# A change to a kernel

A Trainium2 kernel in raw Bass for eight cores. Each change is traced through the code before it is run; then its result is given, and at the end why.

## The inputs

From the reference program:

~~~python
D_MODEL = 1024
BATCH = 16
SEQ = 2048
DEPTH = 1
N_MOD = 9
D_FF = 2816
EPS = 1e-6
ATT_GROUPS = ((128, 1), (512, 4), (2048, 16))
ATT_HEADS_PER_GROUP = 4
ATT_HEADS = ATT_HEADS_PER_GROUP * len(ATT_GROUPS)
ATT_HEAD_DIM = 64
ATT_WIDTH = ATT_HEADS * ATT_HEAD_DIM
ATT_OUT_WIDTH = ATT_HEADS_PER_GROUP * ATT_HEAD_DIM
ALIBI_MAX = 8.0
GLA_HEADS = 4
GLA_KEY_DIM = D_MODEL // 2
GLA_VAL_DIM = D_MODEL
GLA_DK = GLA_KEY_DIM // GLA_HEADS
GLA_DV = GLA_VAL_DIM // GLA_HEADS
GLA_GATE_RANK = 16
GLA_TAU = 16.0
GLA_CHUNK = 64
IN_SPLITS = (ATT_WIDTH, ATT_WIDTH, ATT_WIDTH, GLA_KEY_DIM, GLA_KEY_DIM, GLA_VAL_DIM, GLA_VAL_DIM, GLA_GATE_RANK, D_MODEL, D_MODEL)
IN_WIDTH = sum(IN_SPLITS)
kernel_name = 'hybrid_dilated_attn_gla_macaron_adaln'
def setup_inputs(seed: int = 0) -> dict:
    key = jax.random.key(seed)
    ks = jax.random.split(key, 22)
    f32 = jnp.float32
    def nrm(k, shape, fan_in, scale=1.0):
        return jax.random.normal(k, shape, f32) * (scale * fan_in ** -0.5)
    def gain(k, shape):
        return 1.0 + 0.05 * jax.random.normal(k, shape, f32)
    return {
        'x': jax.random.normal(ks[0], (BATCH, SEQ, D_MODEL), f32),
        'c': jax.random.normal(ks[1], (BATCH, D_MODEL), f32),
        'w_mod': nrm(ks[2], (DEPTH, D_MODEL, N_MOD * D_MODEL), D_MODEL, 0.2),
        'b_mod': 0.01 * jax.random.normal(ks[3], (DEPTH, N_MOD * D_MODEL), f32),
        'g_ffn1': gain(ks[4], (DEPTH, D_MODEL)),
        'ffn1_w1': nrm(ks[5], (DEPTH, D_MODEL, D_FF), D_MODEL),
        'ffn1_w3': nrm(ks[6], (DEPTH, D_MODEL, D_FF), D_MODEL),
        'ffn1_w2': nrm(ks[7], (DEPTH, D_FF, D_MODEL), D_FF),
        'g_mix': gain(ks[8], (DEPTH, D_MODEL)),
        'w_in': nrm(ks[9], (DEPTH, D_MODEL, IN_WIDTH), D_MODEL),
        'q_norm_g': gain(ks[10], (DEPTH, ATT_HEAD_DIM)),
        'k_norm_g': gain(ks[11], (DEPTH, ATT_HEAD_DIM)),
        'gla_gate_up': nrm(ks[12], (DEPTH, GLA_GATE_RANK, GLA_KEY_DIM), GLA_GATE_RANK),
        'gla_gate_bias': 0.1 * jax.random.normal(ks[13], (DEPTH, GLA_KEY_DIM), f32),
        'gla_out_norm_g': gain(ks[14], (DEPTH, GLA_DV)),
        'w_branch_att': nrm(ks[15], (DEPTH, ATT_OUT_WIDTH, D_MODEL), ATT_OUT_WIDTH),
        'w_branch_gla': nrm(ks[16], (DEPTH, GLA_VAL_DIM, D_MODEL), GLA_VAL_DIM),
        'w_out': nrm(ks[17], (DEPTH, D_MODEL, D_MODEL), D_MODEL),
        'g_ffn2': gain(ks[18], (DEPTH, D_MODEL)),
        'ffn2_w1': nrm(ks[19], (DEPTH, D_MODEL, D_FF), D_MODEL),
        'ffn2_w3': nrm(ks[20], (DEPTH, D_MODEL, D_FF), D_MODEL),
        'ffn2_w2': nrm(ks[21], (DEPTH, D_FF, D_MODEL), D_FF),
    }
~~~

## The kernel

This version passes the check below. Parts that the changes do not touch are left out, as marked.

~~~python
import math
from contextlib import ExitStack
import numpy as np
import concourse.bass as bass
import concourse.mybir as mybir
from concourse.bass_utils import run_bass_kernel_spmd
F32 = mybir.dt.float32
BF16 = mybir.dt.bfloat16
AF = mybir.ActivationFunctionType
ALU = mybir.AluOpType
P = 128
S = 2048
D = 1024
DC = 8
NTS = 4
TS = 512
FF = 2816
FC = 22
NB = 2
# ... lines 20 to 23 left out
IN_W = 7440
SLOPES = [2.0 ** (-8.0 * (i + 1) / 12.0) for i in range(12)]
C_ID, C_STEP, C_CAUS = 0, 128, 512
# ... lines 27 to 35 stand in the diff
        self.dcount = {}
        self.group_slots = set()
    def _deps(self, reads, writes):
        deps = set()
        for k in reads:
            t = self.lastw.get(k)
            if t is not None:
                deps.add(t)
        for k in writes:
            t = self.lastw.get(k)
            if t is not None:
                deps.add(t)
            deps.update(self.readers.get(k, ()))
        return deps
    def _commit(self, i, reads, writes):
        for k in reads:
            self.readers.setdefault(k, set()).add(i)
        for k in writes:
            self.lastw[k] = i
            self.readers[k] = set()
# ... lines 56 to 62 stand in the diff
        i = len(self.ops)
        self.dcount[slot] = self.dcount.get(slot, 0) + 1
# ... lines 65 to 71 stand in the diff
        for k in old_keys:
            t = self.lastw.get(k)
            if t is not None:
                toks.add(t)
            toks.update(self.readers.get(k, ()))
        for k in new_keys:
            self.lastw[k] = None
            self.readers[k] = set(toks)
    @staticmethod
    def _cost(it):
        name, kw = it["fn"]
# ... lines 83 to 86 left out
        e = it["eng"]
        if it["dma"] is not None:
# ... lines 89 to 92 left out
        if e == "act":
            return 0.2 + n * 0.83e-3 + (0.19 if kw.get("accum_out") is not None else 0.0)
        if e == "dve":
            if name == "tensor_tensor_scan":
                return 0.12 + n * 2.15e-3
            if kw.get("in1") is not None and kw["out"].ap[-1][0] != 1:
# ... lines 99 to 102 left out
        if name == "tensor_tensor":
            return 0.1 + n * 2.2e-3
        if name == "tensor_scalar":
# ... lines 106 to 112 stand in the diff
        lastpe = None
        for i, it in enumerate(ops):
            if it["eng"] == "pe" and lastpe is not None and ops[units[lastpe][-1]]["key"] == it["key"]:
                units[lastpe].append(i)
                unit_of[i] = lastpe
            else:
                unit_of[i] = len(units)
                units.append([i])
                if it["eng"] == "pe":
                    lastpe = unit_of[i]
        nu = len(units)
        udeps = []
        for k, u_ in enumerate(units):
            d = set()
            for i in u_:
                d.update(unit_of[j] for j in ops[i]["deps"])
            d.discard(k)
            udeps.append(d)
        for k, u_ in enumerate(units):
            for d in udeps[k]:
                assert units[d][0] < u_[-1]
        eng = [ops[u_[0]]["eng"] for u_ in units]
        cost = [sum(self._cost(ops[i]) for i in u_) for u_ in units]
        tab = [None] * nu
        for k, u_ in enumerate(units):
            it = ops[u_[0]]
            if it["eng"] == "act" and it["fn"][0] == "activation":
                tab[k] = self.TAB.get(it["fn"][1]["func"].name)
        bl = [0.0] * nu
        succ = [[] for _ in range(nu)]
        for k in range(nu):
            for d in udeps[k]:
# ... lines 145 to 150 stand in the diff
        cur = None
        bw = 0.0
        seq = {e: [] for e in self.ENG}
        left = nu
        while left:
            best = None
            for e in self.ENG:
                q = queue[e]
                bk = None
                for pos in range(min(self.LOOK[e], len(q))):
                    k = q[pos]
                    st = free[e]
                    ok = True
                    for d in udeps[k]:
                        t = done[d]
                        if t is None:
                            ok = False
                            break
                        if t > st:
# ... lines 170 to 183 stand in the diff
            it = ops[units[k][0]]
            if it["dma"] is not None:
                n = 4.0
                for s in it["fn"][1]["out"].shape:
                    n *= s
                bw = max(bw, st) + n / 230e3
# ... lines 190 to 201 stand in the diff
                place[i] = n
        sig = [False] * len(ops)
        waits = {}
        for e in self.ENG:
            seen = {}
            for i in order[e]:
                need = {}
                for d in ops[i]["deps"]:
                    o = ops[d]
                    if o["dma"] is not None:
                        s, v = ("d", o["dma"][0]), o["dma"][1]
                    else:
                        if o["eng"] == e:
                            assert place[d] < place[i]
                            if e in ("pe", "sp"):
                                continue
                        s, v = ("e", o["eng"]), place[d]
# ... lines 219 to 236 left out
        def run(e, eng):
            for i in order[e]:
                it = ops[i]
                for s, v in waits[i]:
                    if s[0] == "e":
                        eng.wait_ge(sems[s[1]], count[(s[1], v)])
                    else:
                        eng.wait_ge(dsems[s[1]], 16 * (self.dcount[s[1]] if s[1] in self.group_slots else v))
                r = getattr(eng, it["fn"][0])(**it["fn"][1])
                if it["dma"] is not None:
                    r.then_inc(dsems[it["dma"][0]], 16)
                elif sig[i]:
                    r.then_inc(sems[e], 1)
            if e == "sp":
                for slot in final_waits:
                    if self.dcount.get(slot, 0):
                        eng.wait_ge(dsems[slot], 16 * self.dcount[slot])
        @block.tensor
        def _(eng):
            run("pe", eng)
        @block.scalar
        def _(eng):
            run("act", eng)
        @block.vector
        def _(eng):
            run("dve", eng)
        @block.gpsimd
        def _(eng):
            run("pool", eng)
        @block.sync
        def _(eng):
            run("sp", eng)
def build_nc(upto=99, dbg=False, nbr=NB):
# ... lines 270 to 291 left out
    def sb(name, shape, dt):
        return es.enter_context(nc.sbuf_tensor(name, list(shape), dt))
    with es:
# ... lines 295 to 297 left out
        NST = 2
        stg = [sb(f"stg{i}", [P, 2048], F32) for i in range(NST)]
        NWB = 4
# ... lines 301 to 319 left out
        Gmod = sb("Gmod", [P, 3, DC, NB], F32)
# ... lines 321 to 324 left out
        sc = sb("sc", [P, 2, TS], BF16)
        gdT = gsh[0:80, 0:512].bitcast(BF16)
        psum = es.enter_context(nc.psum_tensor("ps", [P, 8 * TS], F32))
# ... lines 328 to 360 left out
        on = arena[:, 32 * KB:34 * KB].rearrange("p (c f) -> p c f", c=4)
# ... lines 362 to 368 left out
        PST_KEYS = [("pst", i) for i in range(7)]
# ... lines 370 to 382 left out
        GD_KEYS = [("gd", t) for t in range(NTS)]
        def kc_view(w, c0, ncol):
            return w.rearrange("(kc p) f -> p kc f", p=P)[:, :, c0:c0 + ncol]
# ... lines 386 to 399 stand in the diff
                return t32[i], ("t32", i)
            def tmpL():
                i = 2 + cnt["tL"] % 2
                cnt["tL"] += 1
                return t32[i], ("t32", i)
            def tmp16():
                i = cnt["t16"] % NT16
                cnt["t16"] += 1
                return t16[i], ("t16", i)
            def alt():
                cnt["alt"] += 1
                return "act" if cnt["alt"] % 2 else "dve"
            def copy_op(eng, out, in_, reads, writes):
                if eng == "act":
                    pg.op("act", ("copy", dict(out=out, in_=in_)), reads, writes)
                else:
                    pg.op(eng, ("tensor_copy", dict(out=out, in_=in_)), reads, writes)
            def mm(out, lhsT, rhs, start, stop, reads, writes):
                pg.op("pe", ("matmul", dict(out=out, lhsT=lhsT, rhs=rhs, start=start, stop=stop)),
                      reads, writes)
            W = dict(dma=0, cast=0, stg=list(range(NST)), wb=list(range(NWB)), staged=[], ready={}, n=0, spare=1, ret=True)
            def w_issue(d):
                pcs, ceng = d
                i = W["stg"].pop(0)
                o = 0
                views = []
                for n_, (src, a, b_) in enumerate(pcs):
                    stv = stg[i][:, o:o + a * b_].rearrange("p (a b) -> p a b", a=a)
                    pg.dma(("dma_start", dict(out=stv, in_=src)), f"stg{i}",
                           writes=[("stg", i)] if n_ == 0 else [("stg", i, n_)])
                    views.append((o, a, b_))
                    o += a * b_
                return i, views, o
            def w_cast(d, st):
                pcs, ceng = d
                i, views, n = st
                j = W["wb"].pop(0)
                rd = [("stg", i)] + [("stg", i, n_) for n_ in range(1, len(pcs))]
                if isinstance(ceng, tuple):
# ... lines 439 to 441 left out
                    sv = stg[i][:, 0:n].rearrange("p (a b) -> p a b", a=a)
                    pg.op(ceng[0], ("tensor_tensor", dict(out=wv, in0=sv, in1=mv, op=ALU.mult)),
                          rd + ["Gb"], [("wb", j)])
                else:
                    copy_op(ceng, wbs[j][:, 0:n], stg[i][:, 0:n], rd, [("wb", j)])
                    if len(pcs) > 1:
                        pg.transfer([("wb", j)] + rd, [("stg", i)] + rd[1:])
# ... lines 449 to 482 left out
            def load_to(dst, dkey, src, a, b_, mulrow=None):
# ... lines 484 to 486 left out
                if mulrow is None:
                    pg.op("pool", ("tensor_copy", dict(out=dst, in_=stv)), [("stg", i)], [dkey])
                else:
                    mv = mulrow.unsqueeze(1).to_broadcast([P, a, b_])
                    pg.op("pool", ("tensor_tensor", dict(out=dst, in0=stv, in1=mv, op=ALU.mult)),
                          [("stg", i), "Gb"], [dkey])
                W["stg"].append(i)
            later = []
            def defer(n, fn):
                later.append([n, fn])
            def tick():
                for it in later:
                    it[0] -= 1
                while True:
                    due = [it for it in later if it[0] <= 0]
# ... lines 502 to 505 left out
            def flush():
                while later:
# ... lines 508 to 514 stand in the diff
            def pro(out, in_, key):
                pg.dma(("dma_start", dict(out=out, in_=in_)), "pro", writes=[key], group=True)
            sst = t32[0][:, 0:P]
# ... lines 518 to 525 left out
                pro(sst[119:120, hh * 64:(hh + 1) * 64], k_norm_g.rearrange("(o p) -> o p", o=1), ("small", 9 + hh))
            pro(ident, consts[:, 0:P], "ident")
            pro(cst[:], consts[:, C_STEP:C_STEP + 384], "cst")
# ... lines 529 to 537 stand in the diff
            def load_xt(b, tt):
                pg.dma(("dma_start", dict(out=xt[:, tt % 2, :], in_=x[b, tt * P:(tt + 1) * P, :])), f"xt{tt % 2}",
                       writes=[("xt", tt % 2)])
            for tt in range(4):
                load_x(0, tt)
            mst = []
            for t in range(8):
                src = kc_view(w_mod, t * 256, 256)
                if t < 7:
                    v = arena[:, t * 8 * KB:(t + 1) * 8 * KB].bitcast(F32).rearrange("p (a b) -> p a b", a=DC)
                    pg.dma(("dma_start", dict(out=v, in_=src)), f"a{t}", writes=[("pst", t)])
                    mst.append((v, ("pst", t)))
                else:
                    i = w_issue(([(src, DC, 256)], None))[0]
                    mst.append((stg[i][:].rearrange("p (a b) -> p a b", a=DC), ("stg", i)))
            SM = [("small", i) for i in range(11)]
            pg.op("dve", ("memset", dict(ap=kst[:, 0:1], constant=EPS)), [], ["kst0"])
            pg.op("dve", ("memset", dict(ap=kst[:, 1:2], constant=1.0)), [], ["kst1"])
            pg.op("dve", ("memset", dict(ap=kst[:, 2:3], constant=math.log(128.0 ** -0.5))), [], ["kst2"])
            pg.op("dve", ("tensor_copy", dict(out=ident_bf[:], in_=ident)), ["ident", ("t32", 2)], ["identbf"])
# ... lines 558 to 560 left out
            pt, ptk, _ = bank()
# ... lines 562 to 581 left out
            def mod_mm(t, wv, wk):
                l = t // 12
                pm, pmk, _ = bank()
                for j in range(2):
                    for kc in range(DC):
                        mm(pm[:, j * 2:j * 2 + 2], wv[:, kc, j * P:(j + 1) * P], cact[:, kc, :],
                           kc == 0, kc == DC - 1, [wk, "cact"], [pmk])
                for b in range(NB):
                    pg.op("dve", ("tensor_tensor", dict(out=modT[:, 2 * t:2 * t + 2, b], in0=pm[:, b:4:2],
                                                        in1=bmodT[:, 2 * t:2 * t + 2], op=ALU.add)),
# ... lines 592 to 596 left out
            def mod_A(l):
                for b in range(NB):
                    pg.op("dve", ("scalar_tensor_tensor", dict(
                        out=Amod[:, l, :, b], in0=modT[:, l * 24 + 8:l * 24 + 16, b], scalar=1.0, in1=gT[:, l, :],
                        op0=ALU.add, op1=ALU.mult)), [("modT", l, 1, b), "smallT"], [("Amod", l, b)])
            def mod_G(l):
                for b in range(NB):
                    pg.op("dve", ("tensor_scalar", dict(
# ... lines 605 to 626 stand in the diff
                    j = t % NWB
                    wv = wbs[j][:, :].rearrange("p (a b) -> p a b", a=DC)
                    copy_op(("dve", "act")[t % 2], wv, v, [vk], [("wb", j)])
                    mod_mm(t, wv, ("wb", j))
                W["stg"].append(mst[7][1][1])
                mod_A(0)
                pg.transfer(PST_KEYS, FFN_KEYS + WX_KEYS)
            for t in range(8, 12):
                bg.append(lambda t=t: mod_tile(t))
            bg.append(lambda: (mod_G(0), make_Gb(0, 0)))
            for l in (1, 2):
                for t in range(12 * l, 12 * l + 12):
                    bg.append(lambda t=t: mod_tile(t))
                bg.append(lambda l=l: (mod_A(l), mod_G(l)))
# ... lines 641 to 652 left out
            def prep(l, tt, src=None, sk=None):
                k = tt % 4
                xn, xk = xbuf(l, k)
                hk = [("h", tt, 0), ("h", tt, 1)] if src is None else [sk]
                hv = h[:, tt, :] if src is None else src
# ... lines 658 to 662 left out
                      [("rr", k)], [("rr", k)])
                pg.op("dve", ("tensor_scalar", dict(out=xn, in0=hv, scalar1=rr[:, k:k + 1], scalar2=None,
                                                    op0=ALU.mult)), hk + [("rr", k)], [xk])
# ... lines 666 to 672 stand in the diff
                    bi = bks[dc // 2][2]
                    o0 = bi * 2 * TS + (dc % 2) * TS + k * P
                    pg.op("pe", ("transpose", dict(out=psum16[:, o0:o0 + P], in_=xn[:, dc * P:(dc + 1) * P],
                                                   identity=ident_bf[:])), [xk, "identbf"], [bks[dc // 2][1]])
                if k < 3:
                    return
                sl = slice(g * TS, (g + 1) * TS)
                for dc in range(DC):
                    bi = bks[dc // 2][2]
                    src = psum16[:, bi * 2 * TS + (dc % 2) * TS:bi * 2 * TS + (dc % 2 + 1) * TS]
                    rd = [bks[dc // 2][1], ("modT", l, 0, b), ("Amod", l, b)]
                    A_, B_ = Amod[:, l, dc, b:b + 1], modT[:, l * 24 + dc, b:b + 1]
                    if (dc // 2) % 2 == 0:
                        pg.op("act", ("activation", dict(out=u[:, dc, sl], in_=src, func=AF.Identity, bias=B_, scale=A_)),
                              rd, [("u", g)])
# ... lines 688 to 694 stand in the diff
                prep(l, tt, src, sk)
                ent = (tt, lambda: turn(l, b, tt))
                pendT.append(ent)
                def go():
                    while ent in pendT:
                        pendT.pop(0)[1]()
                defer(lag, go)
            def ffn(fi, l, b, begin, ready, tail, settled=None):
# ... lines 703 to 705 left out
                def unit(w1t, w3t, fl, j, ts):
                    ensure_u(ts)
                    (w1v, w1k), (w3v, w3k) = w1t, w3t
                    sl = slice(ts * TS, (ts + 1) * TS)
                    pa, pak, _ = bank()
                    pb, pbk, _ = bank()
                    for kc in range(DC):
                        mm(pa, w1v[:, kc, j * P:(j + 1) * P], u[:, kc, sl], kc == 0, kc == DC - 1,
# ... lines 714 to 722 left out
                for (f0, nf, last) in ((0, 8, False), (8, 8, False), (16, 6, True)):
# ... lines 724 to 771 left out
                    for tt in range(16):
                        ts = tt // 4
                        for dh in range(2):
                            po, pok, _ = bank()
# ... lines 776 to 778 left out
                            if plain:
# ... lines 780 to 783 left out
                                po, pok = pm_[:], pmk_
# ... lines 785 to 806 left out
            def tsof(dil, n, nn=1):
# ... lines 808 to 811 left out
                return sorted(set((n + i) // 4 for i in range(nn)))
            STAGES = [(ch, gi) for ch in range(2) for gi in (2, 1, 0)]
            def att_dense(si_):
# ... lines 815 to 818 left out
                units = []
                st_ = {}
                pq_ = {}
                def s1(nm, ts):
                    ensure_u(ts)
                    if "w" not in st_:
# ... lines 825 to 831 stand in the diff
                    i = len(pq_) % 2
                    pg.op("act", ("activation", dict(out=sc[:, i, :], in_=pq, func=AF.Square)), [pqk], [("sc", i)])
                    pq_[(nm, ts)] = (pq, pqk, bi, i)
                def s2(nm, ts):
                    pq, pqk, bi, i = pq_[(nm, ts)]
                    sl = slice(ts * TS, (ts + 1) * TS)
                    dst, gain = (q2[p][:, 0, sl], qg) if nm == "q" else (kb[p][:, sl], kg)
                    pss, pssk, _ = bank()
                    mm(pss, bd_bf[:], sc[:, i, :], True, True, [("sc", i), "bdbf"], [pssk])
                    r32, rk = rstd_from(pss, pssk, 1.0 / 64)
# ... lines 842 to 848 stand in the diff
                        pg.op("dve", ("memset", dict(ap=q2[p][64:128, 0, sl], constant=0.0)),
                              [("qz", p, ts)], [("q", p, ts)])
                items = [(nm, ts) for nm in "qk" for ts in range(NTS)]
                def qk(i):
                    if i < len(items):
                        s1(*items[i])
                    if i > 0:
                        s2(*items[i - 1])
                    if i == len(items):
                        rel(st_["w"][1])
                for i in range(len(items) + 1):
                    units.append(lambda i=i: qk(i))
                blocks = [(r, n) for r in range(dil) for n in range(nb)]
                def vunit(tb):
                    if tb == 0:
                        st_["v"] = get(kc_view(w_in, OFF_AV + gi * 256 + ch * P, P), DC, P)
# ... lines 865 to 871 stand in the diff
                        mm(pv[:, o:o + P], u[:, kc, toks(dil, r, n)], wv[:, kc, :], kc == 0, kc == DC - 1,
                           [wk] + [("u", t) for t in tsof(dil, n)], [pvk])
                    if tb % 4 == 3:
# ... lines 875 to 881 stand in the diff
                    units.append(lambda tb=tb: vunit(tb))
                return units
            def att_core(si_):
# ... lines 885 to 890 left out
                if nb == 1:
                    for r0 in range(0, dil, 4):
                        uns.append([(r0 + a, 0, 1, a * P) for a in range(4)])
                else:
                    for r in range(dil):
                        for n in range(0, nb, 2):
                            uns.append([(r, n, 2, 0), (r, n + 1, 1 if n + 2 == nb else 2, 256)])
                po = {}
                cs = [-SLOPES[gi * 4 + ch * 2 + hh] * dil for hh in range(2)]
                def scores(m):
                    un = uns[m]
                    pss = [bank(), bank()]
                    for hh in range(2):
                        for (r, n, nq, o) in un:
                            ps_, psk, _ = pss[hh]
# ... lines 906 to 909 left out
                    for hh in range(2):
                        ps_, psk, _ = pss[hh]
# ... lines 912 to 919 left out
                        pg.op("dve", ("scalar_tensor_tensor", dict(out=tv, in0=sv, scalar=cs[hh], in1=pv_,
                                                                   op0=ALU.mult, op1=ALU.add)), [psk, "cst"], [("t32", hh)])
# ... lines 922 to 924 left out
                def drain(qd_):
                    for hh in range(2):
                        p_, pk_, bi = po.pop((qd_, hh))
                        if dil == 1:
                            av, pv_ = acc[:, hh, qd_ * TS:(qd_ + 1) * TS], p_
                            ak = [("acc", hh, qd_)]
                        elif dil == 4:
                            av, pv_ = acc[:, hh, toks(4, qd_, 0, 512)], p_
                            ak = [("acc", hh, t) for t in range(NTS)]
                        else:
                            av = acc[:, hh, :].rearrange("p (i c) -> p c i", c=16)[:, qd_ * 4:qd_ * 4 + 4, :]
                            pv_ = p_.rearrange("p (a i) -> p a i", a=4)
                            ak = [("acc", hh, t) for t in range(NTS)]
                        if first:
# ... lines 939 to 945 stand in the diff
                        tb = r * nb + n
                        for hh in range(2):
                            ei = (m % 2) * 2 + hh
                            for c in range(nq):
                                qb_ = tb + c
# ... lines 951 to 957 stand in the diff
                                   [("t16", ei), ("v", p, tb)], [pk_])
                        if tb % 4 == 3:
                            drain(tb // 4)
                def fin(ts):
                    sl = slice(ts * TS, (ts + 1) * TS)
# ... lines 963 to 968 left out
                    for hh in range(2):
                        pr = slice(hh * 64, (hh + 1) * 64)
                        pg.op("dve", ("tensor_tensor", dict(out=oatt[ch][pr, sl], in0=acc[pr, hh, sl], in1=r_[pr, :],
                                                            op=ALU.mult)), [("acc", hh, ts), rk], [("oatt", ch, ts)])
                units = []
# ... lines 974 to 990 left out
            def gd_dense():
                st_ = {}
                def one(ts):
# ... lines 994 to 996 left out
                    pd, pdk, _ = bank()
# ... lines 998 to 1006 left out
            def gla_dense(s):
# ... lines 1008 to 1011 left out
                bt, bk = t32[2 * ((s + 1) % 2) + 1], ("t32", 2 * ((s + 1) % 2) + 1)
                def gates():
# ... lines 1014 to 1017 left out
                    px, pxk, _ = bank()
# ... lines 1019 to 1024 left out
                    pg.op("dve", ("tensor_tensor_scan", dict(
                        out=bt[:], data0=rmask[:], data1=et[:], initial=0.0,
                        op0=ALU.mult, op1=ALU.add)), [ek, "rmask"], [bk])
                    pg.op("act", ("activation", dict(out=et[:], in_=bt[:], func=AF.Exp, bias=kst[:, 2:3], scale=-1.0 / 16)),
                          [bk, "kst2"], [ek])
                    pg.op("act", ("activation", dict(out=ebl[:, p, :], in_=bt[:, 127:512:128], func=AF.Exp,
                                                     scale=-1.0 / 16)), [bk], [("ebl", p)])
                    pg.op("act", ("activation", dict(out=bt[:], in_=bt[:], func=AF.Exp, scale=1.0 / 16)), [bk], [bk])
                def proj(i):
                    (wq, wk2), wk = GW["qk"]
                    w_ = (wq, wk2)[i]
                    pq, pqk, _ = bank()
                    for kc in range(DC):
                        mm(pq, w_[:, kc, :], u[:, kc, sl], kc == 0, kc == DC - 1, [wk, ("u", ts)], [pqk])
                    dst, dk, m_, mk = ((qd[p], ("qd", p), et, ek), (ki[p], ("ki", p), bt, bk))[i]
                    pg.op("dve", ("tensor_tensor", dict(out=dst, in0=pq, in1=m_[:], op=ALU.mult)), [pqk, mk], [dk])
                    if i == 1 and ts == 3:
                        rel(wk)
                st_ = {}
# ... lines 1044 to 1050 stand in the diff
                        mm(pv_[:, o:o + 256], u[:, kc, ts * TS + c4 * P:ts * TS + (c4 + 1) * P], wv[:, kc, :],
                           kc == 0, kc == DC - 1, [wk, ("u", ts)], [pvk])
# ... lines 1053 to 1059 stand in the diff
                if s == 0:
                    def all3():
                        gates()
# ... lines 1063 to 1066 left out
            def gla_core(s):
                hh, ts = s // 4, s % 4
                p = s % 2
                sl = slice(ts * TS, (ts + 1) * TS)
                st_ = {}
                def c1():
                    pa, pak, _ = bank()
                    for c4 in range(4):
                        cs_ = slice(c4 * P, (c4 + 1) * P)
                        mm(pa[:, cs_], ki[p][:, cs_], qd[p][:, cs_], True, True, [("ki", p), ("qd", p)], [pak])
# ... lines 1077 to 1079 left out
                    pt, ptk, bi = bank()
# ... lines 1081 to 1086 left out
                def c2():
                    for c2_ in range(2):
                        pu, puk, _ = bank()
                        for c4 in (2 * c2_, 2 * c2_ + 1):
                            cc = ts * 4 + c4
                            if cc == 15:
                                continue
                            o = (c4 % 2) * 256
                            mm(pu[:, o:o + 256], kt[:, c4, :], gv[p][:, c4, :], True, True,
                               ["kt", ("gv", p, c4)], [puk])
                        for c4 in (2 * c2_, 2 * c2_ + 1):
                            cc = ts * 4 + c4
                            if cc == 15:
                                continue
# ... lines 1101 to 1103 left out
                            else:
                                pp, pc = ((p, c4 - 1) if c4 else (1 - p, 3))
                                pg.op("dve", ("scalar_tensor_tensor", dict(
                                    out=T_[cc % 2], in0=T_[1 - cc % 2], scalar=ebl[:, pp, pc:pc + 1], in1=pu[:, o:o + 256],
                                    op0=ALU.mult, op1=ALU.add)), [puk, ("T", 1 - cc % 2), ("ebl", pp)], [("T", cc % 2)])
                            pg.op("pool", ("tensor_scalar", dict(out=Sbf[:, cc % 6, :], in0=T_[cc % 2],
                                                                 scalar1=ebl[:, p, c4:c4 + 1], scalar2=None, op0=ALU.mult)),
                                  [("T", cc % 2), ("ebl", p)], [("Sbf", cc % 6)])
# ... lines 1112 to 1118 stand in the diff
                    mm(po[:, o:o + 256], am[p][:, c4, :], gv[p][:, c4, :], True, cc == 0, [("sc", p), ("gv", p, c4)], [pok])
                    if cc > 0:
                        mm(po[:, o:o + 256], qd[p][:, cs_], Sbf[:, (cc - 1) % 6, :], False, True,
                           [("qd", p), ("Sbf", (cc - 1) % 6)], [pok])
                    pg.op("act", ("activation", dict(out=on[:, c4, :], in_=po[:, o:o + 256], func=AF.Square,
                                                     accum_out=oss[:, p, c4:c4 + 1])), [pok], [("on", c4), ("oss", p)])
                    if c4 == 3:
# ... lines 1126 to 1129 left out
                        for q4 in range(4):
                            po, pok, bi = st_[q4 // 2]
                            o = (q4 % 2) * 256
# ... lines 1133 to 1139 stand in the diff
                        for c4 in range(4):
                            o0 = bi * 2 * TS + dv * TS + c4 * P
                            pg.op("pe", ("transpose", dict(out=psum16[:, o0:o0 + P], in_=on[:, c4, dv * P:(dv + 1) * P],
                                                           identity=ident_bf[:])), [("on", c4), "identbf"], [ptk])
                    copy_op("dve" if s % 2 else "act", ogla[:, hh * 2:hh * 2 + 2, sl],
                            psum16[:, bi * 2 * TS:(bi + 1) * 2 * TS].rearrange("p (a t) -> p a t", a=2),
                            [ptk], [("ogla", hh, ts)])
                return [c1, c2] + [lambda c4=c4: c3(c4) for c4 in range(4)] + [c4_]
            def gr_dense(hh):
                st_ = {}
                def one(ts, dv):
                    if "w" not in st_:
                        st_["w"] = get(kc_view(w_in, OFF_GR + hh * 256, 256), DC, 256)
                    wv, wk = st_["w"]
                    sl = slice(ts * TS, (ts + 1) * TS)
                    pr, prk, _ = bank()
                    for kc in range(DC):
                        mm(pr, wv[:, kc, dv * P:(dv + 1) * P], u[:, kc, sl], kc == 0, kc == DC - 1, [wk, ("u", ts)], [prk])
# ... lines 1158 to 1206 left out
            def merge_out(b):
                wba_all = w_branch_att.rearrange("(kc p) d -> p kc d", p=P)
                def gate(wgv, wgk, j, ts):
                    sl = slice(ts * TS, (ts + 1) * TS)
                    p1, p1k, _ = bank()
# ... lines 1212 to 1216 left out
                for th in range(2):
                    for dp in range(4):
# ... lines 1219 to 1221 left out
                        for j in range(2):
                            dc = dp * 2 + j
                            for t2 in range(2):
# ... lines 1225 to 1227 left out
                                p2, p2k, _ = bank()
# ... lines 1229 to 1238 left out
                        for j in range(2):
                            dc = dp * 2 + j
                            for t2 in range(2):
# ... lines 1242 to 1244 left out
                                p2, p2k, _ = bank()
# ... lines 1246 to 1259 left out
                    for dh in range(2):
                        wos = []
                        for half in range(2):
                            wos.append(get(wo_all[:, half * 4:half * 4 + 4, dh * 512:(dh + 1) * 512], 4, 512,
                                           ("pool", dh)))
                        for t8 in range(8):
                            tt = th * 8 + t8
                            po, pok, _ = bank()
                            for kc in range(DC):
                                wv, wk = wos[kc // 4]
                                mm(po, merged[:, kc, t8 * P:(t8 + 1) * P], wv[:, kc % 4, :], kc == 0, kc == DC - 1,
                                   [wk, ("mg", kc, t8 // 4)], [pok])
                            pg.op("dve", ("tensor_tensor", dict(
                                out=h[:, tt, dh * 512:(dh + 1) * 512], in0=po, in1=h[:, tt, dh * 512:(dh + 1) * 512],
                                op=ALU.add)), [pok, ("h", tt, dh)], [("h", tt, dh)])
                            if dh == 1:
                                norm_tile(2, b, tt, 2)
                            tick()
                        rel(wos[0][1], wos[1][1])
            prologue_mod()
# ... lines 1280 to 1290 stand in the diff
            for tt in range(8, 16):
                defer(tt // 4, lambda tt=tt: norm_tile(0, 0, tt, 99))
            for b in range(nbr):
                if b == 0:
                    more_slots([])
                ffn(0, 0, b, fewer_slots, lambda: pg.transfer(WX_KEYS, XS_KEYS), lambda tt: norm_tile(1, b, tt, 2))
                run_bg(len(bg))
                mixing(b)
                pg.transfer(GD_KEYS, ["Gb"])
                make_Gb(1, b)
                pg.transfer(GST_KEYS + GSC_KEYS + ON_KEYS, MG_KEYS)
                merge_out(b)
                pg.transfer(OGLA_KEYS, GLO_KEYS + GHI_KEYS)
                pg.transfer(MG_KEYS, W2_KEYS)
# ... lines 1305 to 1307 left out
                def begin(b=b):
                    if more:
                        pg.transfer(GX_KEYS, XT_KEYS)
                        load_xt(b + 1, 0)
                        load_xt(b + 1, 1)
                def tail(tt, b=b):
# ... lines 1314 to 1318 left out
                    if more and tt >= 8:
                        defer(2, lambda: load_x(b + 1, tt))
                        defer(5, lambda: norm_tile(0, b + 1, tt, 2))
                        defer(26 - tt, lambda: load_x(b + 1, tt - 8))
                ffn(1, 2, b, begin, lambda: None, tail, lambda: pg.transfer(OGLA_KEYS + XS2_KEYS, GHI_KEYS))
                if more:
                    pg.transfer(XT_KEYS, GX_KEYS)
                if b + 1 < nbr:
                    make_Gb(0, b + 1)
            flush()
# ... lines 1329 to 1334 stand in the diff
def make_consts():
    cs = np.zeros((P, C_TOT), np.float32)
    cs[:, C_ID:C_ID + P] = np.eye(P, dtype=np.float32)
# ... lines 1338 to 1348 left out
def _run(inputs, upto=99, dbg=False, ncores=8):
    key = (upto, dbg)
    if key not in _NC_CACHE:
        _NC_CACHE[key] = build_nc(upto, dbg)
    nc = _NC_CACHE[key]
# ... lines 1354 to 1379 left out
~~~

## The check

Each version is built for the chip and then run in the instruction-level simulator with its race detector on. The run must end, and the outputs must be finite and agree with the reference within bounds. A version can fail by a data race, a semaphore race, a deadlock, NaN or inf, wrong values, a read of memory that it has not written, or a refusal by the build. The simulator fills memory that was never written with NaN and refuses most reads of bytes that still belong to an earlier tile.

## Change 1, to the kernel above

~~~diff
--- before.py
+++ after.py
@@ -27,9 +27,11 @@
 C_TOT = 640
 class Prog:
     ENG = ("pe", "act", "dve", "pool", "sp")
-    LOOK = {"pe": 48, "act": 24, "dve": 24, "pool": 6, "sp": 1}
+    LOOK = {"pe": 48, "act": 24, "dve": 24, "pool": 6, "sp": 8}
     LAT = 0.12
-    def __init__(self):
+    NBANK = 8
+    def __init__(self, plan=None):
+        self.plan = plan
         self.ops = []
         self.lastw = {}
         self.readers = {}
@@ -56,7 +58,8 @@
     def op(self, eng, fn, reads=(), writes=()):
         deps = self._deps(reads, writes)
         i = len(self.ops)
-        self.ops.append(dict(eng=eng, fn=fn, deps=deps, dma=None, key=tuple(writes)))
+        tiles = set(k[1] for k in tuple(reads) + tuple(writes) if isinstance(k, tuple) and k[0] == "ps")
+        self.ops.append(dict(eng=eng, fn=fn, deps=deps, dma=None, key=tuple(writes), tiles=tiles))
         self._commit(i, reads, writes)
     def dma(self, fn, slot, reads=(), writes=(), group=False, queue="sp"):
         deps = self._deps(reads, writes)
@@ -65,7 +68,7 @@
         if group:
             self.group_slots.add(slot)
             deps = set(d for d in deps if self.ops[d]["dma"] is None or self.ops[d]["dma"][0] != slot)
-        self.ops.append(dict(eng=queue, fn=fn, deps=deps, dma=(slot, self.dcount[slot]), key=tuple(writes)))
+        self.ops.append(dict(eng=queue, fn=fn, deps=deps, dma=(slot, self.dcount[slot]), key=tuple(writes), tiles=()))
         self._commit(i, reads, writes)
     def transfer(self, old_keys, new_keys):
         toks = set()
@@ -106,7 +109,13 @@
             return 0.1 + n * 3.4e-3
         return 0.1 + n * 0.88e-3
     TAB = {"Ln": 0, "Exp": 0, "Silu": 1, "Tanh": 1}
-    def _order(self):
+    def make_plan(self):
+        for spare in (2, 3, 4, 5, 6):
+            p = self._order(spare)
+            if p is not None:
+                return p
+        assert False
+    def _order(self, spare):
         ops = self.ops
         units = []
         unit_of = [0] * len(ops)
@@ -145,6 +154,24 @@
                 succ[d].append(k)
         for k in sorted(range(nu), key=lambda k: -units[k][0]):
             bl[k] = cost[k] + max([bl[q] + 0.15 for q in succ[k]], default=0.0)
+        tile_units = {}
+        for k, u_ in enumerate(units):
+            for i in u_:
+                for t in ops[i]["tiles"]:
+                    tile_units.setdefault(t, set()).add(k)
+        opens = [[] for _ in range(nu)]
+        closes = [[] for _ in range(nu)]
+        for t, us in tile_units.items():
+            f = min(us)
+            assert eng[f] == "pe"
+            opens[f].append(t)
+            for k in us:
+                closes[k].append(t)
+        left_of = {t: len(us) for t, us in tile_units.items()}
+        end_of = {t: 0.0 for t in tile_units}
+        banks = [(0.0, i, None) for i in range(self.NBANK)]
+        bank_of = {}
+        after = {}
         queue = {e: [k for k in range(nu) if eng[k] == e] for e in self.ENG}
         done = [None] * nu
         free = {e: 0.0 for e in self.ENG}
@@ -170,14 +197,22 @@
                             st = t
                     if not ok:
                         continue
+                    if opens[k]:
+                        if len(banks) < len(opens[k]) + (spare if pos else 0):
+                            continue
+                        st = max(st, banks[len(opens[k]) - 1][0])
                     if tab[k] is not None and tab[k] != cur:
                         st += 1.3
-                    if bk is None or st < bk[0] - 1e-9 or (st < bk[0] + 1e-9 and bl[k] > bl[bk[2]] + 3.0):
+                    if bk is None or st < bk[0] - 1e-9 or (e != "sp" and st < bk[0] + 1e-9 and bl[k] > bl[bk[2]] + 3.0):
                         bk = (st, pos, k)
                 if bk is not None and (best is None or bk[0] < best[0]):
                     best = (bk[0], e, bk[1], bk[2])
+            if best is None:
+                return None
             st, e, pos, k = best
             queue[e].pop(pos)
+            for t in opens[k]:
+                bank_of[t], after[t] = banks.pop(0)[1:]
             if tab[k] is not None:
                 cur = tab[k]
             free[e] = st + cost[k]
@@ -190,12 +225,25 @@
                 done[k] = bw + 2.0
             else:
                 done[k] = free[e] + self.LAT + (0.1 if e == "pe" else 0.0)
+            for t in closes[k]:
+                left_of[t] -= 1
+                end_of[t] = max(end_of[t], done[k])
+                if not left_of[t]:
+                    banks.append((end_of[t], bank_of[t], t))
+                    banks.sort(key=lambda q: q[0])
             seq[e].append(k)
             left -= 1
-        return {e: [i for k in seq[e] for i in units[k]] for e in self.ENG}
+        return ({e: [i for k in seq[e] for i in units[k]] for e in self.ENG}, bank_of, after)
     def emit(self, nc, block, sems, dsems, final_waits):
         ops = self.ops
-        order = self._order()
+        order, _, after = self.plan
+        of_tile = {}
+        for i, it in enumerate(ops):
+            for t in it["tiles"]:
+                of_tile.setdefault(t, []).append(i)
+        for t, old in after.items():
+            if old is not None:
+                ops[of_tile[t][0]]["deps"].update(of_tile[old])
         place = [0] * len(ops)
         for e in self.ENG:
             for n, i in enumerate(order[e]):
@@ -386,14 +434,11 @@
         def generate(pg, order):
             cnt = dict(bank=0, t32=0, tL=0, t16=0, alt=0)
             seq = []
-            def bank(hold=False):
-                while cnt["bank"] % 8 in held:
-                    cnt["bank"] += 1
-                i = cnt["bank"] % 8
+            def bank():
+                k = cnt["bank"]
                 cnt["bank"] += 1
-                if hold:
-                    held.add(i)
-                return psum[:, i * TS:(i + 1) * TS], ("ps", i), i
+                i = pg.plan[1][k] if pg.plan else k % 8
+                return psum[:, i * TS:(i + 1) * TS], ("ps", k), i
             def tmp32():
                 i = cnt["t32"] % 2
                 cnt["t32"] += 1
@@ -508,7 +553,6 @@
                     later.pop(0)[1]()
             pendT = []
             ubank = {}
-            held = set()
             def ensure_u(ts):
                 while pendT and pendT[0][0] < 4 * ts + 4:
                     pendT.pop(0)[1]()
@@ -529,9 +573,9 @@
             pro(t32[3][:, 0:P], consts[:, C_CAUS:C_CAUS + P], "caust")
             for pb_ in (0, 32, 64):
                 pro(t32[1][pb_:pb_ + 16, :], gla_gate_up, ("gupst", pb_))
-            def load_x(b, tt):
+            def load_x(b, tt, after=()):
                 pg.dma(("dma_start", dict(out=h[:, tt, :], in_=x[b, tt * P:(tt + 1) * P, :])), f"h{tt}",
-                       writes=[("h", tt, 0), ("h", tt, 1)])
+                       reads=after, writes=[("h", tt, 0), ("h", tt, 1)])
             def store_y(b, tt):
                 pg.dma(("dma_start", dict(out=y[b, tt * P:(tt + 1) * P, :], in_=h[:, tt, :])), f"h{tt}",
                        reads=[("h", tt, 0), ("h", tt, 1)])
@@ -605,22 +649,21 @@
                         out=Gmod[:, l, :, b], in0=modT[:, l * 24 + 16:l * 24 + 24, b], scalar1=1.0, scalar2=0.5,
                         op0=ALU.add, op1=ALU.mult)), [("modT", l, 2, b)], [("Gmod", l, b)])
             def make_Gb(l, b):
-                si = W["stg"].pop(0)
-                dgk = ("stg", si)
-                o32 = stg[si][:, 1024:1024 + P]
-                pg.op("dve", ("memset", dict(ap=o32, constant=1.0)), [], [dgk])
+                o16, ok = tmp16()
+                o32 = o16.bitcast(F32)[:, 0:P]
+                pg.op("dve", ("memset", dict(ap=o32, constant=1.0)), [], [ok])
+                dgv = sc.bitcast(F32)[:].rearrange("p x t -> p (x t)").rearrange("p (a j) -> p a j", a=4)
+                dgk = [("sc", 0), ("sc", 1)]
                 for half in range(2):
-                    dgv = stg[si][:, half * 512:(half + 1) * 512].rearrange("p (a j) -> p a j", a=4)
                     pg.op("dve", ("tensor_tensor", dict(
                         out=dgv, in0=ident_bf[:].unsqueeze(1).to_broadcast([P, 4, P]),
                         in1=Gmod[:, l, half * 4:half * 4 + 4, b].unsqueeze(2).to_broadcast([P, 4, P]),
-                        op=ALU.mult)), ["identbf", ("Gmod", l, b)], [dgk])
+                        op=ALU.mult)), ["identbf", ("Gmod", l, b)], dgk)
                     pb, pbk, _ = bank()
                     for a in range(4):
-                        mm(pb[:, a * P:(a + 1) * P], o32, dgv[:, a, :], True, True, [dgk], [pbk])
+                        mm(pb[:, a * P:(a + 1) * P], o32, dgv[:, a, :], True, True, dgk + [ok], [pbk])
                     pg.op("dve", ("tensor_copy", dict(out=gsh[:, half * 512:(half + 1) * 512], in_=pb)),
                           [pbk], ["Gb"])
-                W["stg"].append(si)
             def prologue_mod():
                 for t in range(8):
                     v, vk = mst[t]
@@ -666,7 +709,7 @@
             def turn(l, b, tt):
                 g, k = tt // 4, tt % 4
                 if k == 0:
-                    ubank[g] = [bank(True) for _ in range(4)]
+                    ubank[g] = [bank() for _ in range(4)]
                 bks = ubank[g]
                 xn, xk = xbuf(l, k)
                 for dc in range(DC):
@@ -688,7 +731,7 @@
                     else:
                         pg.op("dve", ("tensor_scalar", dict(out=u[:, dc, sl], in0=src, scalar1=A_, scalar2=B_,
                                                             op0=ALU.mult, op1=ALU.add)), rd, [("u", g)])
-                held.difference_update(q[2] for q in ubank.pop(g))
+                ubank.pop(g)
             def norm_tile(l, b, tt, lag, src=None, sk=None):
                 while pendT and pendT[0][0] <= tt - 4:
                     pendT.pop(0)[1]()
@@ -825,7 +868,7 @@
                         st_["w"] = get([(kc_view(w_in, o + gi * 256 + ch * P, P), DC, P) for o in (OFF_AQ, OFF_AK)], 0, 0)
                     wq, wk = st_["w"]
                     wv = wq[0 if nm == "q" else 1]
-                    pq, pqk, bi = bank(True)
+                    pq, pqk, bi = bank()
                     for kc in range(DC):
                         mm(pq, wv[:, kc, :], u[:, kc, ts * TS:(ts + 1) * TS], kc == 0, kc == DC - 1,
                            [wk, ("u", ts)], [pqk])
@@ -842,7 +885,6 @@
                     pg.op("dve", ("scalar_tensor_tensor", dict(
                         out=dst, in0=pq, scalar=gain[:, 0:1], in1=r32[:],
                         op0=ALU.mult, op1=ALU.mult)), [pqk, rk, "smallT"], [(nm, p, ts)])
-                    held.discard(bi)
                     if nm == "q":
                         pg.op("dve", ("tensor_copy", dict(out=q2[p][64:128, 1, sl], in_=q2[p][64:128, 0, sl])),
                               [("q", p, ts)], [("qz", p, ts)])
@@ -865,7 +907,7 @@
                     wv, wk = st_["v"]
                     r, n = blocks[tb]
                     if tb % 4 == 0:
-                        st_["b"] = bank(True)
+                        st_["b"] = bank()
                     pv, pvk, bi = st_["b"]
                     o = (tb % 4) * P
                     for kc in range(DC):
@@ -875,7 +917,6 @@
                         copy_op(alt(), va[p][:, tb - 3:tb + 1, :].rearrange("p b (x f) -> p b x f", x=3)[:, :, 0:3:2, :],
                                 pv.rearrange("p (b x f) -> p b x f", b=4, x=2), [pvk],
                                 [("v", p, q) for q in range(tb - 3, tb + 1)])
-                        held.discard(bi)
                     if tb == 15:
                         rel(wk)
                 for tb in range(16):
@@ -939,7 +980,6 @@
                             copy_op("act", av, pv_, [pk_], ak)
                         else:
                             pg.op("dve", ("tensor_tensor", dict(out=av, in0=pv_, in1=av, op=ALU.add)), [pk_] + ak, ak)
-                        held.discard(bi)
                 def pv(m):
                     un = uns[m]
                     for idx, (r, n, nq, o) in enumerate(un):
@@ -951,7 +991,7 @@
                                 qd_ = qb_ // 4
                                 st = (qd_, hh) not in po
                                 if st:
-                                    po[(qd_, hh)] = bank(True)
+                                    po[(qd_, hh)] = bank()
                                 p_, pk_, bi = po[(qd_, hh)]
                                 mm(p_[:, (qb_ % 4) * P:(qb_ % 4 + 1) * P], va[p][:, tb, hh * 64:hh * 64 + P],
                                    t16[ei][:, o + c * P:o + (c + 1) * P], st, tb % 4 == 3 and c == 0,
@@ -1044,7 +1084,7 @@
                 def vproj(c4):
                     wv, wk = GW["v"]
                     if c4 % 2 == 0:
-                        st_["b"] = bank(True)
+                        st_["b"] = bank()
                     pv_, pvk, bi = st_["b"]
                     o = (c4 % 2) * 256
                     for kc in range(DC):
@@ -1053,7 +1093,6 @@
                     if c4 % 2 == 1:
                         copy_op("act" if c4 == 1 else "dve", gv[p][:, c4 - 1:c4 + 1, :],
                                 pv_.rearrange("p (c f) -> p c f", c=2), [pvk], [("gv", p, c4 - 1), ("gv", p, c4)])
-                        held.discard(bi)
                     if c4 == 3 and ts == 3:
                         rel(wk)
                 vs = [lambda c4=c4: vproj(c4) for c4 in range(4)]
@@ -1112,7 +1151,7 @@
                 def c3(c4):
                     cc = ts * 4 + c4
                     if c4 % 2 == 0:
-                        st_[c4 // 2] = bank(True)
+                        st_[c4 // 2] = bank()
                     po, pok, bi = st_[c4 // 2]
                     o = (c4 % 2) * 256
                     cs_ = slice(c4 * P, (c4 + 1) * P)
@@ -1133,7 +1172,6 @@
                             pg.op("dve", ("tensor_scalar", dict(out=on[:, q4, :], in0=po[:, o:o + 256],
                                                                 scalar1=orr[:, p, q4:q4 + 1], scalar2=None, op0=ALU.mult)),
                                   [pok, ("orr", p)], [("on", q4)])
-                            held.discard(bi)
                 def c4_():
                     pt, ptk, bi = bank()
                     for dv in range(2):
@@ -1280,11 +1318,11 @@
             if order:
                 pump(2)
             for tt in range(4, 8):
-                load_x(0, tt)
+                load_x(0, tt, [("pst", 6)])
             if order:
                 pump(4)
             for tt in range(8, 16):
-                load_x(0, tt)
+                load_x(0, tt, [("h", 6 if tt < 12 else 10, 0)])
             for tt in range(8):
                 norm_tile(0, 0, tt, 99)
             ensure_u(1)
@@ -1329,6 +1367,8 @@
             return seq
         seq = generate(Prog(), [])
         pg = Prog()
+        generate(pg, seq)
+        pg = Prog(pg.make_plan())
         generate(pg, seq)
         pg.emit(nc, block, sems, dsems, final_waits=[f"h{i}" for i in range(16)])
     return nc
~~~

### Trace

1. The diff, in order.
 - `LOOK["sp"]` goes from 1 to 8. `NBANK` and `plan` are added.
 - `op` records `tiles` from `("ps", k)` keys. `dma` records none.
 - `make_plan` tries `spare` 2 to 6. `_order` models eight banks and returns order, `bank_of` and `after`.
 - `emit` adds dependencies from the old tile's ops to the new tile's first op.
 - `bank()` gives a fresh key per call. `held` and its discards go.
 - `load_x` takes `after` keys as reads.
 - `make_Gb` moves from a staging buffer to a `t16` tile (ones) and to `sc` (diagonal).
 - The build now runs `generate` three times.

2. PSUM: can two tiles share a bank without order? Take tile k on bank 3, followed by tile m on bank 3. Bank 3 returns to `banks` only when `left_of[t]` reaches 0, so every unit of k is already in the schedule. `after[m] = k`, and `ops[of_tile[m][0]]["deps"].update(of_tile[k])` makes the first matmul of m wait for k's readers on ACT and DVE. Later ops of m depend on that first op through `lastw[("ps", m)]`. PE against PE is skipped in the waits, but it has queue order, and the Trainium skill (TensorE page) says matmuls start and complete in program order. The opening matmul carries the order, so this closes.

3. Initial banks: `(0.0, i, None)` for i = 0 to 7 gives `old is None` and no dependency, which is right because nothing used them before. On `turn`, four calls give four keys, and eight transposes fall into four units of two when consecutive. Each opens one bank. `opens[f]` with `f = min(us)` is a PE unit by the assertion, and the later writers of the tile depend on it, so a later matmul cannot be placed before the opening one.

4. Does the added edge create a cycle? `_order` places units in one global sequence, and an old tile is wholly placed before its successor opens. Every added edge points backwards in that sequence. If a choice of `spare` jams, `best is None` returns None and the next value is tried. No cycle comes from this.

5. `make_Gb` sizes: `sc` is [P, 2, 512] bf16, 2048 bytes per partition, so 512 fp32, viewed as 4 × 128. The ones need 128 fp32 = 512 bytes of a `t16` tile. Both carry their keys (`("sc", 0)`, `("sc", 1)`, `ok`), and the matmul reads `dgk + [ok]`. The second half's DVE write waits for the first half's matmuls through the readers of `sc`. Bytes are written before they are read. The declaration of `t16` is left out.

6. `load_x` with `after`: tiles 4 to 7 read `("pst", 6)`, written by the DMA on slot `a6`. Tiles 8 to 11 read `("h", 6, 0)`, and 12 to 15 read `("h", 10, 0)`. Each names an earlier DMA. In `emit` the branch `if o["dma"] is not None` comes before the same-engine skip, so SP really waits. This closes.

7. `LOOK["sp"] = 8`: which DMAs relied on queue order alone? For `h{tt}`, load and store share keys, so write-after-read and read-after-write edges keep the counts in order. Slot `pro` waits for its total through `group_slots`. `xt` has one key per slot. These close.

8. Slot `stg{i}` differs. `w_issue` writes `[("stg", i)] if n_ == 0 else [("stg", i, n_)]`, both on slot `stg{i}`. The attention weights use two pieces: `get([(... OFF_AQ ...), (... OFF_AK ...)], 0, 0)`, each DC × 128 = 1024 columns. Piece 0 goes to columns 0:1024, piece 1 to 1024:2048. Can piece 1 move before piece 0?

9. Run it. Let Z be a one-piece load into `stg0`, of [8, 256] = 2048 columns, like the modulation weights `kc_view(w_mod, t * 256, 256)`. Its cast reads `rd = [("stg", 0)]` only, since `len(pcs)` is 1, and `pg.transfer` is under `if len(pcs) > 1`. The next load into `stg0` is the pair c0, c1. c0 writes `("stg", 0)` and depends on Z's DMA and Z's cast. c1 writes `("stg", 0, 1)`: on first use `lastw` holds nothing and the dependency set is empty. After an earlier pair it holds only that pair's cast, not Z's.

10. Before the change the SP looked at one entry, so c1 could not go until c0 had waited for Z's cast. Now `min(8, len(q))` entries are examined. c0 has `st` equal to the cast's done time, or is not ok while the cast is unplaced. c1 has `st = free["sp"]`, which is smaller. With `st < bk[0] - 1e-9` c1 is picked. With `NST = 2`, staging loads are close in the queue, so c1 normally enters the window while Z is in flight or Z's cast still runs.

11. `emit` derives waits only from `deps`. c1 therefore carries no wait for Z's cast, and its own position before c0 removes the inherited one. c1 writes `stg0[:, 1024:2048]` while Z's DMA writes or Z's cast reads the same bytes. The Trainium skill (DMA page) states that DMAs through the same queue are not ordered by it, and that only the completion semaphore orders them. Nothing orders these accesses.

12. The same hoist disturbs counts. With Z as v = m, its cast waits for `16 * m`, and c1's increments can help reach it early. The DMA page warns of exactly this for two DMAs sharing one semaphore. When the one-piece load is the V weight, [8, 128] = 1024 columns, the bytes are disjoint from c1 and only the count is wrong.

13. Could hidden lines close it? Lines 449 to 482 hold the staging pump and `get`. The printed `w_issue` and `w_cast` define the keys, and neither joins `("stg", i, 1)` to a one-piece cast. The verdict rests on these.

14. Forecast: the bank planner looks sound. The wider SP window breaks the second staging piece, whose key lacks the earlier occupant's reader. The first transition from full 2048-column tiles to a pair should show overlapping unordered accesses, a data race. The shared semaphore is the close second, and a schedule in which the pieces overlap only in counts would show that one first.

Verdict before the run: it fails with a data race (chance of passing: 24 in 100).

### Result

The version failed with a data race.

~~~text
RaceCondition: Single-core race (core 0)
WRITE(stg1) without proper synchronization with prior op WRITE(stg1) that updates d_stg1 to 432, but this WRITE only waited on d_stg1 >= 416. Both are SDMA packets (numbered per (queue, engine) ring, over the whole run, in the order their producers registered them): prior is packets on HWDGE queue of SP (qSPDynamicHW) engines 0,1,2,3,4,5,6,7,8,9,10,11,12,13,14,15 (#95 on engine 0); current is packets on HWDGE queue of SP (qSPDynamicHW) engines 0,1,2,3,4,5,6,7,8,9,10,11,12,13,14,15 (#96 on engine 0): same ring (engine 0), but no packet from #95 up to (not including) #96 carries DMB or WB, and a [cut]
Prior Instruction I-33715 :  SP DMACopy out=[dt.float32@stg1_set:[[2048, 128], [256, 8], [1, 256]]] in=[dt.float32@w_mod_set+7680:[[9216, 128], [1179648, 8], [1, 256]]] queue=qSPDynamicHW mode=Copy oob_is_err=True cce_op=AluOpType.bypass single_packet=False ant_dge_precooked=True  update:S[d_stg1]+=16
Current Instruction I-33716 :  SP DMACopy out=[dt.float32@stg1_set+1024:[[2048, 128], [128, 8], [1, 128]]] in=[dt.float32@w_in_set+1280:[[7440, 128], [952320, 8], [1, 128]]] queue=qSPDynamicHW mode=Copy oob_is_err=True cce_op=AluOpType.bypass single_packet=False ant_dge_precooked=True  update:S[d_stg1]+=16
~~~

## Trying a fix

Steps 8 to 11 found it: I-33715 loads all of `stg1` from `w_mod` and brings `d_stg1` to 432; I-33716, piece 1 at column 1024 from `w_in`, waited only for 416. A repair can give `("stg", i, n_)` the predecessors of `("stg", i)`; `w_issue` can do so for every piece.

~~~diff
--- before.py
+++ after.py
@@ -467,4 +467,5 @@
                 pcs, ceng = d
                 i = W["stg"].pop(0)
+                pg.transfer([("stg", i)], [("stg", i, n_) for n_ in range(1, len(pcs))])
                 o = 0
                 views = []
~~~

Before piece 0 is recorded, each later piece inherits the last write and all readers of `("stg", i)`, so both pieces wait for the previous load and its cast, and the cast's count cannot be helped by a later increment. The dependency sets match, so ties keep queue order. No memory or semaphore is added. The remaining risk is a second fault of the wider window or of the bank plan that this race hid, perhaps behind a left-out line. Chance of passing: 83 in 100.

The patched version passed the check.

The pass confirms that the inherited predecessors remove the reported race; the patched version was not run on a chip. The patch cures the fault: piece 1 now waits for the previous load and its cast. It gives up only the unsafe overlap with them and keeps the wider SP window and the bank plan.

## Why change 1 failed

A dependency tracked by key orders a DMA only against earlier uses recorded under that key. `w_issue` names piece 1 apart from piece 0, and a one-piece load and its cast never enter piece 1's key. With `"sp": 1` queue position protected these lines: piece 1 stayed behind piece 0, whose wait covered the earlier load and its cast.

A chip would be exposed too: the Trainium skill's DMA page says DMAs through one queue are not ordered and only the completion semaphore orders them. The failing version was not run on a chip.

The trace in hindsight. The forecast was right, and steps 8 to 11 decided it.

Step 9 says "After an earlier pair it holds only that pair's cast, not Z's". The copy path in `w_cast` calls `transfer`, which sets `lastw` to None and leaves as readers the piece DMAs and that cast; the conclusion stands. The wait on 416 need not be such a leftover: the `w_mod` load I-33715 writes `("stg", 1)` and so depends on the load before it on that slot, increment 26 (416 = 16 × 26), and SP meets that wait before it issues I-33716. Which op gave the wait is not printed.

The count doubt in step 12 was not reported. The same missing edge underlies it, and the `transfer` in the patched version supplies that edge. Step 5 left the declaration of `t16` open; the pass of the patched version settles it for the check.

To carry over. When a scheduler may reorder DMAs on a queue, check that every piece of a split load has its own dependency on the buffer's previous load and readers, rather than inheriting it from the piece issued before it.
